# A change to a kernel

A Trainium2 kernel in raw Bass. Each change is traced through the code before it is run; then its result is given, and at the end why.

## The inputs

From the reference program:

~~~python
D_MODEL = 1024
BATCH = 1
SEQ = 256
DEPTH = 2
HEAD_DIM = 64
ROPE_THETA = 10000.0
Q_BLOCK = 128
MLA_HEADS = 4
MLA_NOPE = 64
MLA_ROPE = 32
MLA_V = 64
MLA_Q_LORA = 256
MLA_KV_LORA = 128
MOBA_HEADS = 6
MOBA_BLOCK = 256
MOBA_TOPK = 3
MOBA_Q_CHUNK = 32
DIL_HEADS = 6
DIL_PAIRS = ((128, 1), (512, 4), (2048, 16))
MLA_W = MLA_HEADS * MLA_V
MOBA_W = MOBA_HEADS * HEAD_DIM
DIL_W = DIL_HEADS * HEAD_DIM
MIX_W = MLA_W + MOBA_W + DIL_W
SPLITS = (MLA_Q_LORA, MLA_KV_LORA, MLA_ROPE, 3 * MOBA_W, 3 * DIL_W)
N_IN = sum(SPLITS)
N_EXPERTS = 64
N_GROUPS = 8
EXP_PER_GROUP = N_EXPERTS // N_GROUPS
TOP_K = 2
D_EXPERT = 256
MOE_BLOCK = 128
ALPHA = (2 * DEPTH) ** 0.25
BETA = (8 * DEPTH) ** -0.25
LN_EPS = 1e-5
RMS_EPS = 1e-6
kernel_name = "hymba_mla_moba_dilated_grouped_moe"
_drawn_inputs = setup_inputs
def setup_inputs(seed: int = 0) -> dict:
    key = jax.random.key(seed)
    ks = jax.random.split(key, 17)
    def nrm(k, shape, scale):
        return jax.random.normal(k, shape, jnp.float32) * scale
    x = nrm(ks[0], (BATCH, SEQ, D_MODEL), 1.0)
    col = jnp.concatenate([
        jnp.ones((MLA_Q_LORA + MLA_KV_LORA + MLA_ROPE + 2 * MOBA_W,), jnp.float32),
        jnp.full((MOBA_W,), BETA, jnp.float32),
        jnp.ones((2 * DIL_W,), jnp.float32),
        jnp.full((DIL_W,), BETA, jnp.float32)])
    w_in = nrm(ks[1], (DEPTH, D_MODEL, N_IN), D_MODEL ** -0.5) * col
    mla_q_norm = 1.0 + nrm(ks[2], (DEPTH, MLA_Q_LORA), 0.02)
    mla_w_uq = nrm(ks[3], (DEPTH, MLA_Q_LORA, MLA_HEADS * (MLA_NOPE + MLA_ROPE)), MLA_Q_LORA ** -0.5)
    mla_kv_norm = 1.0 + nrm(ks[4], (DEPTH, MLA_KV_LORA), 0.02)
    kv_col = jnp.tile(jnp.concatenate([jnp.ones((MLA_NOPE,), jnp.float32), jnp.full((MLA_V,), BETA, jnp.float32)]), MLA_HEADS)
    mla_w_ukv = nrm(ks[5], (DEPTH, MLA_KV_LORA, MLA_HEADS * (MLA_NOPE + MLA_V)), MLA_KV_LORA ** -0.5) * kv_col
    w_out = nrm(ks[6], (DEPTH, MIX_W, D_MODEL), MIX_W ** -0.5 * BETA)
    ln1_g = 1.0 + nrm(ks[7], (DEPTH, D_MODEL), 0.02)
    ln1_b = nrm(ks[8], (DEPTH, D_MODEL), 0.02)
    router_w = nrm(ks[9], (D_MODEL, N_EXPERTS), D_MODEL ** -0.5)
    router_b = nrm(ks[10], (N_EXPERTS,), 0.01)
    moe_w1 = nrm(ks[11], (DEPTH, N_EXPERTS, D_MODEL, D_EXPERT), D_MODEL ** -0.5)
    moe_w3 = nrm(ks[12], (DEPTH, N_EXPERTS, D_MODEL, D_EXPERT), D_MODEL ** -0.5)
    moe_w2 = nrm(ks[13], (DEPTH, N_EXPERTS, D_EXPERT, D_MODEL), D_EXPERT ** -0.5 * BETA)
    ln2_g = 1.0 + nrm(ks[14], (DEPTH, D_MODEL), 0.02)
    ln2_b = nrm(ks[15], (DEPTH, D_MODEL), 0.02)
    return {"x": x, "w_in": w_in, "mla_q_norm": mla_q_norm, "mla_w_uq": mla_w_uq,
            "mla_kv_norm": mla_kv_norm, "mla_w_ukv": mla_w_ukv, "w_out": w_out,
            "ln1_g": ln1_g, "ln1_b": ln1_b, "router_w": router_w, "router_b": router_b,
            "moe_w1": moe_w1, "moe_w3": moe_w3, "moe_w2": moe_w2,
            "ln2_g": ln2_g, "ln2_b": ln2_b}
def setup_inputs(seed=0):
    import zlib
    import numpy as np
    out = dict(_drawn_inputs(seed))
    spreads = {}
    factors = {'mla_q_norm': 8.0, 'mla_kv_norm': 8.0}
    for name, (base, spread) in spreads.items():
        noise = np.random.default_rng([zlib.crc32(name.encode()), seed]).standard_normal(out[name].shape)
        drawn = base * np.exp(spread * noise) if base else spread * noise
        out[name] = __import__('jax').numpy.asarray(drawn.astype(out[name].dtype))
    for name, factor in factors.items():
        out[name] = (out[name] * factor).astype(out[name].dtype)
    return out
~~~

## The kernel

This version passes the check below. Parts that the changes do not touch are left out, as marked.

~~~python
import numpy as np
DEPTH, SEQ, DM = 2, 256, 1024
P = 128
NT = SEQ // P
ROPE_THETA = 10000.0
MLA_HEADS, NOPE, ROPE, VDIM = 4, 64, 32, 64
Q_LORA, KV_LORA = 256, 128
HEADS, HD = 6, 64
GW = HEADS * HD
N_IN = Q_LORA + KV_LORA + ROPE + 6 * GW
QK = NOPE + ROPE
DC = DM // P
NE, NG, EPG, FE, TOP_K = 64, 8, 8, 256, 2
BLK = 32
NB = P // BLK
# ... lines 16 to 23 left out
W13, W2 = 2 * DC * FE, 2 * DM
# ... lines 25 to 28 left out
LAST_COLS = ((0, 512), (512, 768), (768, 1024))
DIL_PAIRS = ((128, 1), (512, 4), (2048, 16))
def shape_constants():
    parts = {}
    r = np.arange(P)
    parts["ident"] = np.eye(P)
    parts["before"] = (r[:, None] < r[None, :])
    parts["ones"] = np.ones((P, P))
    parts["fold"] = (r[:, None] % BLK == np.arange(BLK)[None, :])
    parts["slot"] = np.broadcast_to(1 + np.arange(BLK), (P, BLK))
    for name, dim in (("64", HD), ("32", ROPE)):
        inv = np.float32(ROPE_THETA) ** (-np.arange(0, dim, 2, dtype=np.float32) / np.float32(dim))
        ang = np.arange(SEQ, dtype=np.float32)[:, None] * inv.astype(np.float32)[None, :]
        for fn, v in (("cos", np.cos(ang)), ("sin", np.sin(ang)), ("nsin", -np.sin(ang))):
            parts[fn + name] = v.reshape(NT, P, dim // 2).transpose(1, 0, 2).reshape(P, -1)
    q = np.broadcast_to(r[:, None] + P, (P, SEQ))
    k = np.broadcast_to(np.arange(SEQ), (P, SEQ))
# ... lines 46 to 56 left out
def program(nc, a, consts, const_at, out):
# ... lines 58 to 72 left out
    with ctx:
# ... lines 74 to 76 left out
        x = sb("x", NT * DM)[:, :].rearrange("p (t d) -> p t d", t=NT)
# ... lines 78 to 80 left out
        w2_even = sb("w2_even", NB * W2)
        w13_mem = sb("w13_odd", NB * W13)
        w2_mem = sb("w2_odd", NB * W2)
# ... lines 84 to 86 left out
        def w2_views(mem):
            return [mem[:, k * W2:(k + 1) * W2].rearrange("p (c d) -> p c d", c=2) for k in range(NB)]
        def pair_views(mem):
            return [mem[:, q * 2 * W2:(q + 1) * 2 * W2].rearrange("p (c d) -> p c d", c=4) for q in range(NB // 2)]
        w2_pairs = [pair_views(w2_even), pair_views(w2_mem)]
        w13_slots = [w13_views(w13_even), w13_views(w13_mem)]
        w2_slots = [w2_views(w2_even), w2_views(w2_mem)]
# ... lines 94 to 105 left out
        within(w2_even)
# ... lines 107 to 114 left out
        q1, k1 = [part(3 * SEQ).rearrange("p (i t) -> p i t", i=3) for i in range(2)]
# ... lines 116 to 119 left out
        at[1] = 3 * W13
        qaT, kaT, q0, k0 = [part(3 * SEQ).rearrange("p (i t) -> p i t", i=3) for i in range(4)]
# ... lines 122 to 127 stand in the diff
        oT = w2_mem[:, W2:2 * W2].rearrange("p (c t) -> p c t", c=DC)
        zb = moe_mem[:, 2 * DM:3 * DM], moe_mem[:, DM:2 * DM]
        seed_mem = moe_mem[:, DM:2 * DM].rearrange("p (c t) -> p c t", c=DC)
# ... lines 131 to 134 left out
        ckvT = part(SEQ)
# ... lines 136 to 138 left out
        assert at[1] <= 3 * W2
        at[1] = 3 * W2
        cqT = part(2 * SEQ).rearrange("p (c t) -> p c t", c=2)
# ... lines 142 to 150 left out
        hT_mem = partial[:, 1, 0:2 * P]
        hT = hT_mem.rearrange("p (c s) -> p c s", c=2)
        hT_pair = hT_mem.rearrange("p (c s) -> p c s", c=4)
        y_rows = moe_mem[:, 2 * 2 * FE:2 * 2 * FE + DM]
        stretch_diag = [chosen[:, t, :] for t in range(NT)]
        by_tensor = ((0, 0, 1), (0, 1, 2), (1, 0, 3))
# ... lines 157 to 168 left out
        assert at[1] <= DM
        def const(name, lo=0, hi=None):
            o, n = const_at[name]
            return CT[:, o + lo:o + (n if hi is None else hi)]
        ident = const("ident")
# ... lines 174 to 189 left out
        bank = [ctx.enter_context(nc.psum_tensor(f"bank{i}", [P, 512], F)) for i in range(8)]
# ... lines 191 to 196 left out
        class Signal:
            def __init__(self, name, per_layer=0, start=0):
                self.sem, self.per_layer = ctx.enter_context(nc.semaphore(name)), per_layer
                self.start = start
# ... lines 201 to 204 left out
        stored = Signal("stored")
        quarter_in = [Signal(f"block_0_quarter_{q}_in", 16) for q in range(2)]
# ... lines 207 to 213 stand in the diff
        x_ready = Signal("x_ready", 4)
        xT_psum, xT_dve, xT_act = Signal("xT_psum", 9), Signal("xT_dve", 3), Signal("xT_act", 8)
# ... lines 216 to 235 left out
        picked, rank_psum, routed = Signal("picked", 2), Signal("rank_psum", 3), Signal("routed", 1)
        chosen_first = Signal("first_tile_chosen", 1)
# ... lines 238 to 244 stand in the diff
        gated_ok, scT_psum, scT_sb = Signal("gated_ok"), Signal("scT_psum"), Signal("scT_sb")
        hT_psum, hT_sb = Signal("hT_psum"), Signal("hT_sb")
        y2_psum, y2_dve, y2_act, y_added = (
            Signal("y2_psum", start=2), Signal("y2_dve"), Signal("y2_act"), Signal("y_added", start=NT))
        pool_step = Signal("pool_step", POOL_STEPS)
        w2_last_in = [[Signal(f"w2_last_part{i}_row{c}_in", 16) for c in range(2)] for i in range(3)]
# ... lines 251 to 258 left out
        def after(eng, l, sig, n):
            eng.wait_ge(sig.sem, l * sig.per_layer + (n + sig.start))
        def plain(eng):
            eng.sem_inc(passed.sem, 1)
        def batches_before(eng, base):
            return eng.snap(base, min_val=0, max_val=DEPTH * BATCHES * MAX_ROUNDS)
        def start_batches(eng, base, l):
            after(eng, l, routed, 1)
            plain(eng)
            m = eng.value_load(iters[0:1, 0:1], min_val=BATCHES - 2, max_val=BATCHES * MAX_ROUNDS - 2)
            return m, batches_before(eng, base)
        def load_ln(eng, l):
            for j, v in enumerate("gb"):
                eng.dma_start(ln2_gb[:, j, :], a[f"ln2_{v}"][l].partition_broadcast(P)).then_inc(ln_in.sem, 16)
        block = ctx.enter_context(nc.Block())
        @block.sync
        def _(sp):
            sp.dma_start(x[:, 0, :], x_in[:, 0, :]).then_inc(x_loaded[0].sem, 16)
            base = sp.alloc_register("sp_batches")
            sp.reg_mov(base, 0)
            for l in range(DEPTH):
# ... lines 280 to 302 left out
                b0 = batches_before(sp, base)
                sp.wait_ge(part_psum.sem, b0 * NB + (part_psum.start - NB))
# ... lines 305 to 309 left out
                if l:
                    sp.wait_ge(part_psum.sem, b0 * NB + (part_psum.start - 1))
                    load_ln(sp, l - 1)
                sp.wait_ge(y2_psum.sem, b0 + y2_psum.start)
                def load_latent(to, source, dims):
                    sp.dma_start(to.rearrange("p (h d) -> p h d", h=MLA_HEADS),
# ... lines 316 to 332 left out
                for v, name in enumerate(("ln1_g", "ln1_b")):
# ... lines 334 to 336 left out
                    sp.dma_start(n2_cols[:, v, :].rearrange("p (h c) -> p h c", h=2),
                                 a[("ln2_g", "ln2_b")[v]].rearrange("l (h p c) -> l p h c", h=2, c=4)[l]
# ... lines 339 to 368 left out
                m, b0 = start_batches(sp, base, l)
                def load_first(j, back, e, parity, last=False, by_matrix=False):
                    for k in range(NB):
# ... lines 372 to 374 left out
                        sp.wait_ge(part_psum.sem, (b0 + j) * NB + (part_psum.start + k + 1 - back))
                        plain(sp)
                        load_w13(e, k, parity, last, (1,) if by_matrix and k == 0 else (0, 1))
                def load_batch(j, back, e, parity, last=False):
                    load_first(j, back, e, parity, last)
                    sp.wait_ge(y2_psum.sem, (b0 + j) + (y2_psum.start + 1 - back // NB))
                    plain(sp)
                load_first(2, 2 * NB, 2, 0, by_matrix=True)
                sp.wait_ge(y2_psum.sem, b0 + (2 + y2_psum.start + 1 - 2))
                plain(sp)
# ... lines 385 to 392 left out
                load_batch(m, 2 * NB, BATCHES - 2, 0)
# ... lines 394 to 400 stand in the diff
                                     ).then_inc(sigs[c].sem, 16)
                if l == DEPTH - 1:
                    sp.wait_ge(part_psum.sem, (b0 + m) * NB + (part_psum.start + 2 * NB - 1))
                    load_ln(sp, l)
                sp.reg_add(base, base, m + 2)
# ... lines 406 to 411 left out
        def _(pool):
# ... lines 413 to 416 left out
            for l in range(DEPTH):
                def powers(i, lo, n):
                    after(pool, l, pow_in, i + 1)
                    nc.gpsimd.tensor_tensor(rstd[:, lo:lo + n], ms[:, lo:lo + n], const("minus_half", 0, n),
# ... lines 421 to 452 left out
        def _(pe):
            for sig in (part_psum, y2_psum, y_added):
                pe.sem_inc(sig.sem, sig.start)
            base = pe.alloc_register("pe_batches")
            pe.reg_mov(base, 0)
            mm = nc.tensor.matmul
            def keep_warm(n, where=bank[3]):
                for i in range(n):
                    mm(where[:, 0:P], ident, ident, start=True, stop=True)
            pe.wait_ge(warm_set.sem, 1)
            for i in range(12):
# ... lines 464 to 469 stand in the diff
                    for h in range(2):
# ... lines 471 to 475 left out
                        for c in range(4):
                            to = bank[2 * h + c // 2] if l and t == 0 else bank[2 * t + h]
                            last = nc.tensor.transpose(to[:, c * P:(c + 1) * P], xh[:, c, :], ident)
                        last.then_inc(xT_psum.sem, 1)
                def transpose_z(t, q, to):
                    zc = zb[t][:, q * 256:(q + 1) * 256].rearrange("p (d c) -> p c d", c=2)
                    for c in range(2):
                        last = nc.tensor.transpose(to[:, c * P:(c + 1) * P], zc[:, c, :], ident)
# ... lines 484 to 492 left out
                def project_latents(t):
                    n = IN_COLS[0][1]
                    for c in range(DC):
# ... lines 496 to 506 left out
                        last = mm(bank[t][:, 0:n], xT[:, c, t * P:(t + 1) * P], w_blk[0][:, c, :],
# ... lines 508 to 510 left out
                def product(to, rows, weights, fresh):
                    for c in range(DC // 2):
                        last = mm(to[:, 0:GW], rows[:, c, :], weights[:, c, :], start=fresh and c == 0,
# ... lines 514 to 522 left out
                def product_2(p):
                    if p == 1:
                        after(pe, l, comb, 3)
                    elif p == 2:
# ... lines 527 to 552 left out
                def turn(i):
# ... lines 554 to 556 left out
                    for pair in range(3):
                        last = nc.tensor.transpose(turn_bank[i][:, pair * P:(pair + 1) * P],
                                                   roped[i % 2][:, pair * P:(pair + 1) * P], ident)
                    last.then_inc(ropT_psum.sem, 1)
                def latent_scores():
                    after(pe, l, comb, 7)
                    after(pe, l, upT_sb, 2)
                    for q_cols, k_cols in ((slice(0, P), slice(0, P)), (slice(P, SEQ), slice(0, SEQ))):
                        out_cols = slice(q_cols.start, q_cols.start + k_cols.stop)
                        for h in range(MLA_HEADS):
                            rows = slice(64 * (h % 2), 64 * (h % 2) + 64)
                            mm(score_bank[h][:, out_cols], qaT[rows, h // 2, q_cols], kaT[rows, h // 2, k_cols],
# ... lines 569 to 743 left out
                def route(t, chunks, copied):
# ... lines 745 to 747 left out
                    for c in chunks:
                        last = mm(bank[0][:, t * NE:(t + 1) * NE], xT[:, c, t * P:(t + 1) * P], router[:, c, :],
# ... lines 750 to 752 left out
                def turn_rows(t):
                    for c in range(DC):
                        last = nc.tensor.transpose(Y[t][c // 4][:, c % 4 * P:(c % 4 + 1) * P], xc[:, t, c, :], ident)
                    last.then_inc(seed_psum.sem, 1)
                def seed_rows(t):
                    for c in range(DC):
                        for h in range(2):
                            rows = slice(64 * h, 64 * h + 64)
                            last = mm(Y[t][h].rearrange("p (d c) -> p c d", c=DC)[:, c, :], seed_mem[rows, c, :],
                                      ident[rows, rows], start=c == 0, stop=True, skip_group_check=True)
# ... lines 763 to 781 left out
                mm(rank[:, 0:NE], const("before"), key[:, 0, :], start=True, stop=True,
                   skip_group_check=True)
                mm(rank[:, NE:2 * NE], const("ones"), key[:, 0, :], start=True, stop=False, skip_group_check=True
# ... lines 785 to 794 left out
                def gather_first(t):
                    for c in range(DC):
                        if c == 6:
                            after(pe, l, *((routed, 1) if t else (z_lin, 2)))
                        last = mm(first_bank[c // 2][:, c % 2 * P:(c % 2 + 1) * P], xc[:, t, c, :], chosen[:, t, :],
                                  start=t == 0 and c in (0, 2), stop=t == 1, skip_group_check=True)
                        if t == 1 and c % 2:
                            last.then_inc((gathered[0], first_mid, first_late, gathered[1])[c // 2].sem, 1)
# ... lines 803 to 806 left out
                keep_warm(7, bank[7])
                after(pe, l, picked, 2)
                mm(rank[:, NE:2 * NE], const("before"), key[:, 1, :], start=False, stop=True,
                   skip_group_check=True).then_inc(rank_psum.sem, 1)
                for t in range(NT):
                    last = mm(bank[0][:, 2 * NE:3 * NE], const("ones"), key[:, t, :], start=False, stop=t == 1,
                              skip_group_check=True)
                last.then_inc(rank_psum.sem, 1)
                keep_warm(2, bank[7])
                after(pe, l, n_ready, 2)
                pe.wait_ge(chosen_ok.sem, batches_before(pe, base) + 1)
                gather_first(1)
                def gather(b):
                    pe.wait_ge(chosen_ok.sem, b + 1)
                    for c in range(DC):
                        for t in range(NT):
                            last = mm(bank[2 + c // 4][:, c % 4 * P:(c % 4 + 1) * P], xc[:, t, c, :],
                                      chosen[:, t, :], start=t == 0, stop=t == 1)
                        if c % 4 == 3:
                            last.then_inc(gathered[c // 4].sem, 1)
                def up_gate(j, parity, k):
                    b = b0 + (j + parity)
                    pe.wait_ge(w13_in[parity][k].sem, (b0 + j) * 16 + (32 - 16 * l * (parity and k == NB - 1)))
# ... lines 830 to 832 left out
                    for c in range(DC):
# ... lines 834 to 836 left out
                        last = mm(bank[k % 2][BLK * q:BLK * (q + 1), :], xg[:, c, BLK * k:BLK * (k + 1)],
                                  w[:, :, c, :], start=c < 4, stop=c >= 4)
                    last.then_inc(part_psum.sem, 1)
                def first_up_gate():
# ... lines 841 to 853 stand in the diff
                                  start=c < 4, stop=c >= 4, skip_group_check=True)
                    last.then_inc(gate_first.sem, 1)
                    for c in range(DC):
                        q = c % 4
                        last = mm(bank[2][BLK * q:BLK * (q + 1), FE:2 * FE], xg[:, c, 0:BLK], w[:, 1, c, :],
                                  start=False, stop=c >= 4, skip_group_check=True)
                    last.then_inc(part_psum.sem, 1)
                def up_or_gate(m_, to):
                    for c in range(DC):
                        q = c % 4
                        last = mm(to[BLK * q:BLK * (q + 1), 0:FE], xg[:, c, BLK * (NB - 1):BLK * NB],
                                  w13_slots[1][NB - 1][:, m_, c, :], start=c < 4, stop=c >= 4)
                    return last
                def fold(to, cols):
                    for k in range(NB):
                        last = mm(to[BLK * k:BLK * (k + 1), 0:cols.stop - cols.start], const("fold"), partial[:, k, cols],
                                  start=True, stop=True)
                    return last
                def turn_gated(to):
# ... lines 873 to 883 stand in the diff
                    pe.wait_ge(hn_ok.sem, b + 1)
                    for c in range(4):
                        for z in range(2):
                            last = mm(bank[1][64 * z:64 * z + 64, SEQ + 64 * c:SEQ + 64 * c + 64],
                                      hn[:, 64 * c:64 * c + 64], slots_of[z], start=True, stop=True)
                    last.then_inc(hT_psum.sem, 1)
                    pe.wait_ge(hT_sb.sem, b + 1)
                def down_pairs(j, parity):
                    for k in (0, 2):
                        pe.wait_ge(w2_in[parity][k].sem, (b0 + j) * 8 + (16 - 16 * l * parity))
                    plain(pe)
                    for h in range(2):
                        for c in range(4):
                            for k in range(NB):
                                q, z = k // 2, k % 2
                                rows = slice(64 * z, 64 * z + 64)
                                last = mm(bank[2 + h][BLK * k:BLK * (k + 1), :], hT_pair[rows, c, BLK * q:BLK * (q + 1)],
                                          w2_pairs[parity][q][rows, c, 512 * h:512 * h + 512], start=c == 0, stop=c == 3)
                    last.then_inc(y2_psum.sem, 1)
                def down(parity, c, lo, hi, to):
                    for k in range(NB):
                        last = mm(to[BLK * k:BLK * (k + 1), 0:hi - lo], hT[:, c, BLK * k:BLK * (k + 1)],
                                  w2_slots[parity][k][:, c, lo:hi], start=c == 0, stop=c == 1)
                    return last
                def add_rows(t, lo, hi):
                    h = lo // 512
                    return mm(Y[t][h][:, lo - 512 * h:hi - 512 * h], scatter[:, t * P:(t + 1) * P], y_rows[:, lo:hi],
                              start=False, stop=True, skip_group_check=True)
                def all_down(j, parity):
                    pe.wait_ge(w2_in[parity][0].sem, (b0 + j) * 8 + (16 - 16 * l * parity))
                    pe.wait_ge(w2_in[parity][2].sem, (b0 + j) * 8 + (16 - 16 * l * parity))
# ... lines 915 to 919 left out
                    last.then_inc(y2_psum.sem, 1)
# ... lines 921 to 924 left out
                def first_batch():
# ... lines 926 to 932 left out
                    pe.wait_ge(part_dve.sem, b0 * 2 + 2)
                    pe.wait_ge(part_act.sem, b0 * 2 + 2)
                    fold(bank[0], slice(0, 2 * FE)).then_inc(gu_psum.sem, 1)
                    pe.wait_ge(gated_ok.sem, b0 + 1)
                    turn_gated(bank[1])
                    pe.wait_ge(scT_sb.sem, b0 + 1)
                    turn_hidden(b0)
# ... lines 940 to 943 left out
                    pe.wait_ge(y2_dve.sem, b0 + 1)
                    pe.wait_ge(y2_act.sem, b0 + 1)
                    gather(b0 + 1)
                    add_all()
                def batch(j, parity, pairs=True):
                    b = b0 + (j + parity)
                    pe.wait_ge(xg_dve.sem, b + 1)
# ... lines 951 to 959 left out
                    (turn_hidden_pairs if pairs else turn_hidden)(b)
                    pe.wait_ge(xg_dve.sem, b + 2)
# ... lines 962 to 966 left out
                def last_batch(j):
                    b = b0 + (j + 1)
                    pe.wait_ge(xg_dve.sem, b + 1)
# ... lines 970 to 973 left out
                    keep_warm(2, bank[2])
# ... lines 975 to 977 left out
                    keep_warm(2, bank[2])
# ... lines 979 to 981 left out
                    pe.wait_ge(w13_in[1][NB - 1].sem, (b0 + j) * 16 + (16 - 16 * l))
                    up_or_gate(1, bank[2]).then_inc(part_psum.sem, 1)
# ... lines 984 to 991 stand in the diff
                    after(pe, l, w2_last_in[0][1], 16)
                    down(1, 1, *first, bank[2]).then_inc(y2_part.sem, 1)
                    after(pe, l, w2_last_in[1][0], 16)
# ... lines 995 to 998 left out
                    after(pe, l, w2_last_in[1][1], 16)
                    down(1, 1, *third, bank[3]).then_inc(y2_part.sem, 1)
                    after(pe, l, w2_last_in[2][0], 16)
# ... lines 1002 to 1005 left out
                    after(pe, l, w2_last_in[2][1], 16)
                    down(1, 1, *fourth, bank[0]).then_inc(y2_psum.sem, 1)
# ... lines 1008 to 1011 left out
                m, b0 = start_batches(pe, base, l)
# ... lines 1013 to 1018 left out
                last_batch(m)
# ... lines 1020 to 1028 stand in the diff
                mm(bank[i][:, :], stretch_diag[t], x[:, t, h * 512:(h + 1) * 512], start=False, stop=True
                   ).then_inc(out_psum.sem, 1)
        @block.vector
        def _(v):
            base = v.alloc_register("dve_batches")
            v.reg_mov(base, 0)
# ... lines 1035 to 1042 left out
            for l in range(DEPTH):
# ... lines 1044 to 1060 left out
                def finish_rows(t):
                    after(v, l, xT_psum, 2 * t + 2)
                    after(v, l - 1, ln_in, 32)
                    for v_, op in ((0, ALU.mult), (1, ALU.add)):
                        for h in range(2):
                            cols = slice(h * 512, (h + 1) * 512)
                            last = tt(x[:, t, cols], x[:, t, cols], ln2_gb[:, v_, cols], op)
# ... lines 1068 to 1076 left out
                def tables(dim, t, heads):
                    h = dim // 2
                    cos, sin, nsin = (const(f"{f}{dim}", t * h, (t + 1) * h) for f in ("cos", "sin", "nsin"))
# ... lines 1080 to 1083 left out
                def combine(n, p, need, copies, to, one, other):
                    after(v, l, prod, 7 * p + need)
                    after(v, l, copied, 3 * p + copies)
                    signal(tt(to, one, other[:, 0:GW], ALU.add), comb, 4 * p + n)
# ... lines 1088 to 1100 left out
                def weight_sum(p, n):
# ... lines 1102 to 1107 left out
                    elif n == 2:
                        ins = tt(t_sum[p][1], b11, t_sum[p][0], ALU.subtract)
                    elif n == 3:
# ... lines 1111 to 1120 left out
                def squares(t):
                    after(v, l, h_act, t + 1)
                    for i, (o, n) in enumerate(((0, Q_LORA), (Q_LORA, KV_LORA))):
# ... lines 1124 to 1164 left out
                def mask(n):
# ... lines 1166 to 1170 left out
                    for t, (lo, hi) in enumerate(((0, P), (P, SK))):
                        last = nc.vector.tensor_tensor_reduce(
                            out=probs[n % PROBS][:, lo:hi], in0=score_bank[n if n < MLA_HEADS else n % 2][:, lo:hi],
                            in1=const(mask, P if t == 0 else 0, SEQ),
# ... lines 1175 to 1177 left out
                def scale_probs(n):
                    after(v, l, e_done, n + 1)
                    link(nc.vector.reciprocal(inv_sum[:, 2 * n:2 * n + 2], row_sum[:, 2 * n:2 * n + 2]))
                    for t, (lo, hi) in enumerate(((0, P), (P, SK))):
                        last = ts(probs[n % PROBS][:, lo:hi], probs[n % PROBS][:, lo:hi],
# ... lines 1183 to 1238 left out
                stt(out=router, in0=bank[7][:, 0:NE].unsqueeze(1).broadcast_to([P, DC, NE]), scalar=-1.0 / DM, in1=router,
# ... lines 1240 to 1254 left out
                def scores(t):
                    after(v, l, pow_out, 2 + t)
                    link(ts(shift[:, t:t + 1], mean_var[:, t, 0:1], rstd[:, 4 + t:5 + t], -1.0, ALU.mult, ALU.mult))
                    after(v, l, z_psum, t + 1)
# ... lines 1259 to 1264 stand in the diff
                    link(tt(sbias[:, t, :], sg[:, t, :], router_bias, ALU.add))
                    for g in range(NG):
                        last = nc.vector.max(top8[:, t, g, :], sbias[:, t, g * EPG:(g + 1) * EPG])
                    link(last)
                def select(t):
# ... lines 1270 to 1275 left out
                    link(nc.vector.max(find_mem[:, 0:8], v1[:, t, :]))
                    link(nc.vector.match_replace(ew[:, t, :], find_two, v1[:, t, :], BIG))
# ... lines 1278 to 1286 stand in the diff
                    return tt(chosen[:, t, :].rearrange("p (k s) -> p k s", k=NB),
                              const("slot").unsqueeze(1).broadcast_to([P, NB, BLK]), here, ALU.is_equal)
# ... lines 1289 to 1306 left out
                def copy_gathered(g):
                    v.wait_ge(gathered[0].sem, g + 1)
# ... lines 1309 to 1311 left out
                    last.then_inc(xg_dve.sem, 1)
# ... lines 1313 to 1324 left out
                link(add_quarter(2))
# ... lines 1326 to 1334 stand in the diff
                after(v, l, rank_psum, 3)
                link(nc.vector.tensor_reduce(red[:, 0:1], bank[0][:, 2 * NE:3 * NE], X, ALU.max))
# ... lines 1337 to 1353 stand in the diff
                    def choose_next():
                        v.wait_ge(gathered[1].sem, b + 1)
                        choose(e_next, b + 1)
                    if not last_of_all and not first:
                        choose_next()
                    for k in (0, 2):
# ... lines 1360 to 1366 stand in the diff
                    gate_in, up = bank[0][:, 0:FE], bank[3][:, 0:FE] if last_of_all else bank[0][:, FE:2 * FE]
                    stt(out=eg, in0=eg, scalar=1.0, in1=gate_in, op0=ALU.add, op1=ALU.mult).then_inc(dve_batch_step.sem, 1)
                    v.wait_ge(dve_batch_step.sem, b + 1)
                    if last_of_all:
# ... lines 1371 to 1375 left out
                        stt(out=hn, in0=eg, scalar=0.5, in1=up, op0=ALU.mult, op1=ALU.mult).then_inc(hn_ok.sem, 1)
# ... lines 1377 to 1383 stand in the diff
                            last = ts(seed_mem[:, c, :], Y[1][1][:, (c - 4) * P:(c - 3) * P], g_cols[:, 0, c:c + 1],
                                      g_cols[:, 1, c:c + 1], ALU.mult, ALU.add)
                        last.then_inc(seed_dve.sem, 1)
                    if not last_of_all:
                        v.wait_ge(scT_psum.sem, b + 1)
                        weigh(e_next, b + 1)
                    if last_of_all:
                        after(v, l, y2_part, 1)
                    else:
                        v.wait_ge(y2_psum.sem, b + (y2_psum.start + 1))
# ... lines 1394 to 1404 left out
                v.reg_add(base, base, m + 2)
                b1 = batches_before(v, base)
# ... lines 1407 to 1410 left out
                def part_sums(t, i):
                    lo, hi = LAST_COLS[i]
                    h = lo // 512
                    return nc.vector.bn_stats(stats[:, t, i, :], Y[t][h][:, lo - 512 * h:hi - 512 * h])
# ... lines 1415 to 1425 left out
                if l < DEPTH - 1:
                    deviation(0)
                moments(1, 7, LN_EPS / ALPHA ** 2, 3)
                if l < DEPTH - 1:
                    deviation(1)
                else:
                    after(v, l, ln_in, 32)
                    for t in range(NT):
                        for h in range(2):
                            cols = slice(h * 512, (h + 1) * 512)
                            stt(out=x[:, t, cols], in0=Y[t][h][:, :], scalar=mean_var[:, t, 0:1], in1=ln2_gb[:, 0, cols],
# ... lines 1437 to 1439 left out
                    stt(out=x[:, 1, 512:], in0=x[:, 1, 512:], scalar=rstd[:, 7:8], in1=ln2_gb[:, 1, 512:],
                        op0=ALU.mult, op1=ALU.add).then_inc(out_dve.sem, 1)
        @block.scalar
        def _(act):
            base = act.alloc_register("act_batches")
            act.reg_mov(base, 0)
# ... lines 1446 to 1451 left out
            for l in range(DEPTH):
# ... lines 1453 to 1484 left out
                def exps(n):
                    after(act, l, s_masked, n + 1)
                    for t, (lo, hi) in enumerate(((0, P), (P, SK))):
                        c = 2 * n + t
                        last = fn(probs[n % PROBS][:, lo:hi], probs[n % PROBS][:, lo:hi], ACT.Exp,
# ... lines 1490 to 1497 left out
                def take_output(i):
                    after(act, l, o_psum, i + 1)
                    copy(oT[:, i, :], o_bank[:, 0:SEQ]).then_inc(o_sb.sem, 1)
# ... lines 1501 to 1511 left out
                for c in range(2):
                    fn(cqT[:, c, :], bank[4][:, c * SEQ:(c + 1) * SEQ], ACT.Identity, scale=g_q[:, c:c + 1])
                fn(ckvT, bank[5][:, 0:SEQ], ACT.Identity, scale=g_kv).then_inc(cT_sb.sem, 1)
# ... lines 1515 to 1527 left out
                for i, dst in enumerate((qaT, kaT)):
# ... lines 1529 to 1532 left out
                    copy(dst[:, 2, :], bank[6 + i][:, 0:SEQ]).then_inc(upT_sb.sem, 1)
# ... lines 1534 to 1577 left out
                    copy(xT[:, 2 * q:2 * q + 2, P:2 * P],
                         (bank[3], bank[7])[q - 2][:, 0:256].rearrange("p (c t) -> p c t", c=2)).then_inc(xT_act.sem, 1)
# ... lines 1580 to 1586 stand in the diff
                        last = fn(xg[:, c, :], bank[3][:, (c - 4) * P:(c - 3) * P], ACT.Identity,
                                  scale=g_cols[:, 0, c:c + 1], bias=g_cols[:, 1, c:c + 1])
                    last.then_inc(xg_act.sem, 1)
# ... lines 1590 to 1601 stand in the diff
                def squash():
                    return fn(eg, bank[0][:, 0:FE], ACT.Tanh, scale=0.5).then_inc(eg_ok.sem, 1)
                def copy_scatter(b, source):
                    act.wait_ge(scT_psum.sem, b + 1)
                    copy(scatter, source[:, 0:SEQ]).then_inc(scT_sb.sem, 1)
                def batch(j, first=False):
                    b = b0 + j
# ... lines 1609 to 1617 left out
                    act.wait_ge(y2_psum.sem, b + (y2_psum.start + 1))
# ... lines 1619 to 1623 left out
                def last_batch(j):
                    b = b0 + j
# ... lines 1626 to 1633 left out
                    (lo, hi), (end, _) = LAST_COLS[1:]
                    after(act, l, y2_part, 2)
                    copy(y_rows[:, lo:hi], bank[3][:, 0:hi - lo]).then_inc(y_third_sb.sem, 1)
                    act.wait_ge(y2_psum.sem, b + (y2_psum.start + 1))
                    copy(y_rows[:, end:], bank[0][:, 0:DM - end]).then_inc(y2_act.sem, 1)
# ... lines 1639 to 1643 left out
                act.reg_add(base, base, m + 2)
                if l < DEPTH - 1:
                    normalise(l, 0)
            for t in range(NT):
                after(act, DEPTH - 1, pow_out, 4 + t)
                fn(stretch_diag[t], ident, ACT.Identity, scale=rstd[:, 6 + t:7 + t]).then_inc(stretch_ok.sem, 1)
            for n, (t, h, i) in enumerate(by_tensor):
                act.wait_ge(out_psum.sem, n + 1)
                copy(x[:, t, h * 512:(h + 1) * 512], bank[i][:, :]).then_inc(out_act.sem, 1)
def kernel(**inputs):
# ... lines 1654 to 1662 left out
    shape = (1, SEQ, DM)
# ... lines 1664 to 1667 left out
~~~

## The check

Each version is built for the chip and then run in the instruction-level simulator with its race detector on. The run must end, and the outputs must be finite and agree with the reference within bounds. A version can fail by a data race, a semaphore race, a deadlock, NaN or inf, wrong values, a read of memory that it has not written, or a refusal by the build. The simulator fills memory that was never written with NaN and refuses most reads of bytes that still belong to an earlier tile.

## Change 1, to the kernel above

~~~diff
--- before.py
+++ after.py
@@ -122,6 +122,7 @@
         qT, kT = (q0, q1), (k0, k1)
         va = part(NT * MLA_HEADS * VDIM).rearrange("p (t h d) -> p t h d", t=NT, h=MLA_HEADS)
         s3 = s_part()
+        ln2_b_row = w2_even[0:1, 2 * W2:2 * W2 + DM]
         ln2_gb = w2_even[:, 3 * W2:3 * W2 + 2 * DM].rearrange("p (v d) -> p v d", v=2)
         within(w2_mem)
         xT = part(DC * SEQ).rearrange("p (c t) -> p c t", c=DC)
@@ -207,7 +208,7 @@
         block_in = [Signal(f"block_{b}_in", (32 if b else 16)) for b in range(7)]
         w_out_in = [Signal(f"w_out_half{h}_in", 16) for h in range(2)]
         mla_w_in = Signal("mla_weights_in", 8 * 16)
-        ln_in = Signal("ln2_scales_in", 2 * 16)
+        ln_in, b_row_in = Signal("ln2_scales_in", 2 * 16), Signal("ln2_b_row_in")
         w13_in = [[Signal(f"w13_{parity}_in{k}") for k in range(NB)] for parity in ("even", "odd")]
         w2_in = [[Signal(f"w2_{parity}_in{k}") for k in range(NB)] for parity in ("even", "odd")]
         small_set, warm_set = Signal("small_set"), Signal("warm_set")
@@ -238,7 +239,7 @@
         chosen_ok, xg_dve, xg_act = Signal("chosen_ok"), Signal("xg_dve"), Signal("xg_act")
         gate_first = Signal("first_gate_matrix_used", 1)
         first_mid, first_late = Signal("first_batch_mid", 1), Signal("first_batch_late", 1)
-        first_begin_sb, first_mid_sb = Signal("first_batch_begin_sb", 1), Signal("first_batch_mid_sb", 1)
+        first_dve, first_act = Signal("first_columns_dve", 3), Signal("first_columns_act", 3)
         gathered = Signal("gathered_first_half"), Signal("gathered_second_half")
         part_psum, part_dve, part_act = Signal("part_psum", start=2 * NB), Signal("part_dve"), Signal("part_act")
         gu_psum, eg_ok, hn_ok = Signal("gu_psum"), Signal("eg_ok"), Signal("hn_ok")
@@ -394,7 +395,11 @@
                 load_w2_pairs(BATCHES - 2, 0)
                 load_batch(m, NB, BATCHES - 1, 1, True)
                 last = l * NE + (BATCHES - 1) * NB
-                for sigs, (lo, hi) in zip(w2_last_in, LAST_COLS):
+                for i, (sigs, (lo, hi)) in enumerate(zip(w2_last_in, LAST_COLS)):
+                    if l == DEPTH - 1 and i == 2:
+                        sp.wait_ge(y2_psum.sem, (b0 + m) + (y2_psum.start + 1))
+                        plain(sp)
+                        sp.dma_start(ln2_b_row, a["ln2_b"][l:l + 1, :]).then_inc(b_row_in.sem, 16)
                     for c in range(2):
                         sp.dma_start(w2_mem[:, :].rearrange("p (k c d) -> p c k d", k=NB, c=2)[:, c, :, lo:hi],
                                      w2[last:last + NB].rearrange("e p (c d) -> p c e d", c=2)[:, c, :, lo:hi]
@@ -464,6 +469,9 @@
                 mm(bank[7][:, 0:P], moe_mem[:, 0:P], moe_mem[:, 0:P], start=True, stop=True)
             pe.wait_ge(ident_in.sem, 16)
             xc = x.rearrange("p t (c d) -> p t c d", c=DC)
+            def offset(n):
+                t, h, i = by_tensor[n]
+                mm(bank[i][:, :], const("ones")[0:1, :], ln2_b_row[:, h * 512:(h + 1) * 512], start=True, stop=False)
             slots_of = [ident.rearrange("p (q z s) -> p z q s", q=2, z=2)[:, z] for z in range(2)]
             for l in range(DEPTH):
                 def transpose_x(t):
@@ -841,13 +849,11 @@
                     pe.wait_ge(w13_in[0][0].sem, b0 * 16 + 32)
                     w = w13_slots[0][0]
                     for c in range(DC):
-                        if c == 0:
-                            after(pe, l, first_begin_sb, 1)
-                        elif c == 2:
-                            after(pe, l, first_mid_sb, 1)
-                        elif c == 4:
+                        if c in (0, 2, 4):
+                            after(pe, l, first_dve, c // 2 + 1)
+                            after(pe, l, first_act, c // 2 + 1)
+                        elif c == 6:
                             pe.wait_ge(xg_dve.sem, b0 + 1)
-                        elif c == 6:
                             pe.wait_ge(xg_act.sem, b0 + 1)
                         q = c % 4
                         last = mm(bank[2][BLK * q:BLK * (q + 1), 0:FE], xg[:, c, 0:BLK], w[:, 0, c, :],
@@ -873,11 +879,11 @@
                     for t in range(NT):
                         last = nc.tensor.transpose(to[:, t * P:(t + 1) * P], gated[:, t, :], ident)
                     last.then_inc(scT_psum.sem, 1)
-                def turn_hidden(b):
+                def turn_hidden(b, to=bank[1]):
                     hc = hn.rearrange("p (f c) -> p c f", c=2)
                     pe.wait_ge(hn_ok.sem, b + 1)
                     for c in range(2):
-                        last = nc.tensor.transpose(bank[1][:, SEQ + c * P:SEQ + (c + 1) * P], hc[:, c, :], ident)
+                        last = nc.tensor.transpose(to[:, SEQ + c * P:SEQ + (c + 1) * P], hc[:, c, :], ident)
                     last.then_inc(hT_psum.sem, 1)
                     pe.wait_ge(hT_sb.sem, b + 1)
                 def turn_hidden_pairs(b):
@@ -984,8 +990,12 @@
                     pe.wait_ge(scT_sb.sem, b + 1)
                     pe.wait_ge(part_act.sem, b * 2 + 2)
                     fold(bank[3], slice(FE, 2 * FE)).then_inc(gu_psum.sem, 1)
-                    keep_warm(3, bank[2])
-                    turn_hidden(b)
+                    if l == DEPTH - 1:
+                        pe.wait_ge(b_row_in.sem, 16)
+                        offset(0)
+                    else:
+                        keep_warm(3, bank[2])
+                    turn_hidden(b, bank[0])
                     first, third, fourth = LAST_COLS
                     after(pe, l, w2_last_in[0][0], 16)
                     down(1, 0, *first, bank[2])
@@ -1020,9 +1030,8 @@
                 if l < DEPTH - 1:
                     keep_warm(9)
                 pe.reg_add(base, base, m + 2)
-            after(pe, DEPTH - 1, ln_in, 32)
-            for t, h, i in by_tensor:
-                mm(bank[i][:, :], ident, ln2_gb[:, 1, h * 512:(h + 1) * 512], start=True, stop=False)
+            for n in (1, 2):
+                offset(n)
             for n, (t, h, i) in enumerate(by_tensor):
                 pe.wait_ge(stretch_ok.sem, t + 1)
                 pe.wait_ge(centered.sem, n + 1)
@@ -1259,6 +1268,8 @@
                     after(v, l, logit_bias_ok, 1)
                     signal(stt(out=ez[:, t, :], in0=bank[0][:, t * NE:(t + 1) * NE], scalar=rstd[:, 4 + t:5 + t],
                                in1=logit_bias, op0=ALU.mult, op1=ALU.add), z_lin, t + 1)
+                    if t == 1:
+                        scale_gates(0)
                     after(v, l, z_exp, t + 1)
                     link(ts(ez[:, t, :], ez[:, t, :], 1.0, None, ALU.add))
                     link(nc.vector.reciprocal(sg[:, t, :], ez[:, t, :]))
@@ -1278,9 +1289,10 @@
                     signal(ts(key[:, t, :], ew[:, t, :], BIG, None, ALU.is_equal), picked, t + 1)
                 def weigh_scores(t):
                     link(tt(gate[:, t, :], sg[:, t, :], key[:, t, :], ALU.mult))
-                def weights(t):
+                def sum_inverse(t):
                     link(nc.vector.tensor_reduce(red[:, 2 + t:3 + t], gate[:, t, :], X, ALU.add))
                     link(nc.vector.reciprocal(red[:, 4 + t:5 + t], red[:, 2 + t:3 + t]))
+                def scale_gates(t):
                     link(ts(gate[:, t, :], gate[:, t, :], red[:, 4 + t:5 + t], 1.0 / ALPHA, ALU.mult, ALU.mult))
                 def choose_tile(e, t):
                     here = pos[:, t, bass.ds(e * NB, NB)].unsqueeze(2).broadcast_to([P, NB, BLK])
@@ -1326,9 +1338,10 @@
                 link(add_quarter(3))
                 moments(1, 5, LN_EPS, 3)
                 weigh_scores(0)
-                weights(0)
+                sum_inverse(0)
                 scores(1)
                 select(1)
+                weigh_scores(1)
                 b0 = batches_before(v, base)
                 place(1).then_inc(chosen_ok.sem, 1)
                 v.wait_ge(chosen_ok.sem, b0 + 1)
@@ -1337,17 +1350,18 @@
                 link(ts(v1[:, 0, 0:MAX_ROUNDS - 1], const("thresholds"), red[:, 0:1], None, ALU.is_lt))
                 link(nc.vector.tensor_reduce(red[:, 1:2], v1[:, 0, 0:MAX_ROUNDS - 1], X, ALU.add))
                 signal(ts(iters[:, :], red[:, 1:2], float(BATCHES), float(BATCHES - 2), ALU.mult, ALU.add), routed, 1)
-                weigh_scores(1)
                 after(v, l, cols_in, 96)
                 def scale_first(c):
                     return ts(xg[:, c, :], first_bank[c // 2][:, c % 2 * P:(c % 2 + 1) * P], g_cols[:, 0, c:c + 1],
                               g_cols[:, 1, c:c + 1], ALU.mult, ALU.add)
                 v.wait_ge(gathered[0].sem, b0 + 1)
-                scale_first(0)
-                scale_first(1).then_inc(first_begin_sb.sem, 1)
+                scale_first(0).then_inc(first_dve.sem, 1)
+                after(v, l, first_mid, 1)
+                scale_first(2).then_inc(first_dve.sem, 1)
                 after(v, l, first_late, 1)
-                scale_first(4)
-                scale_first(5).then_inc(xg_dve.sem, 1)
+                scale_first(4).then_inc(first_dve.sem, 1)
+                v.wait_ge(gathered[1].sem, b0 + 1)
+                scale_first(6).then_inc(xg_dve.sem, 1)
                 m, b0 = start_batches(v, base, l)
                 def batch(j, last_of_all, e_next, first=False, pairs=False):
                     b = b0 + j
@@ -1360,7 +1374,8 @@
                         v.wait_ge(part_psum.sem, b * NB + (part_psum.start + k + 1))
                         nc.vector.tensor_copy(partial[:, k, :], bank[2 if first and k == 0 else 0][:, :]).then_inc(part_dve.sem, 1)
                         if first and k == 0:
-                            weights(1)
+                            sum_inverse(1)
+                            scale_gates(1)
                             weigh(0, b)
                             choose_next()
                     v.wait_ge(eg_ok.sem, b + 1)
@@ -1377,7 +1392,7 @@
                     if not last_of_all and not first:
                         copy_gathered(b + 1)
                     v.wait_ge(hT_psum.sem, b + 1)
-                    nc.vector.tensor_copy(hT_mem, bank[1][:, SEQ:2 * SEQ]).then_inc(hT_sb.sem, 1)
+                    nc.vector.tensor_copy(hT_mem, bank[0 if last_of_all else 1][:, SEQ:2 * SEQ]).then_inc(hT_sb.sem, 1)
                     if first:
                         after(v, l, seed_psum, 2)
                         for c in range(4, DC):
@@ -1580,7 +1595,7 @@
                 route(1)
                 after(act, l, cols_in, 96)
                 seeds(0, range(DC))
-                m, b0 = start_batches(act, base, l)
+                b0 = batches_before(act, base)
                 def copy_gathered(g):
                     act.wait_ge(gathered[1].sem, g + 1)
                     for c in range(4, DC):
@@ -1590,12 +1605,15 @@
                 def scale_first(c):
                     return fn(xg[:, c, :], first_bank[c // 2][:, c % 2 * P:(c % 2 + 1) * P], ACT.Identity,
                               scale=g_cols[:, 0, c:c + 1], bias=g_cols[:, 1, c:c + 1])
+                act.wait_ge(gathered[0].sem, b0 + 1)
+                scale_first(1).then_inc(first_act.sem, 1)
                 after(act, l, first_mid, 1)
-                scale_first(2)
-                scale_first(3).then_inc(first_mid_sb.sem, 1)
+                scale_first(3).then_inc(first_act.sem, 1)
+                after(act, l, first_late, 1)
+                scale_first(5).then_inc(first_act.sem, 1)
                 act.wait_ge(gathered[1].sem, b0 + 1)
-                scale_first(6)
                 scale_first(7).then_inc(xg_act.sem, 1)
+                m, b0 = start_batches(act, base, l)
                 def copy_partial(b, k):
                     act.wait_ge(part_psum.sem, b * NB + (part_psum.start + k + 1))
                     copy(partial[:, k, :], bank[k % 2][:, :]).then_inc(part_act.sem, 1)
~~~

### Trace

1. The hunks in order.
 - `ln2_b_row` names partition 0 of `w2_even`, columns 2*W2 to 2*W2+DM.
 - `b_row_in` is a new semaphore.
 - `first_dve` and `first_act`, three per layer, replace `first_begin_sb` and `first_mid_sb`.
 - SP loads the row once, before the third pair of last w2 loads.
 - PE gets `offset(n)`, a one-row matmul into `bank[i]`.
 - `first_up_gate` gets new waits.
 - `turn_hidden` takes a bank, and the last batch uses bank[0]; DVE's `hT_mem` copy follows it.
 - The closing offsets lose the `ln_in` wait.
 - DVE splits `weights` into `sum_inverse` and `scale_gates`, and moves `weigh_scores(1)`.
 - DVE takes even and ACT odd first columns of `xg`.
 - ACT's `start_batches` moves after its columns.

2. Row bytes. W2 = 2*1024 = 2048, so the row is columns 4096 to 5119, inside slot 2 of the even w2 memory; `ln2_gb` begins at 6144, so the two are disjoint. Does the DMA overwrite weights in use? SP waits `y2_psum` at (b0+m)+3. With start 2 and one increment per batch, batch 0 brings b0+3, and batch m, the last even one, brings b0+m+3. That batch waited on `w2_in` before its matmuls, so both the old DMA and the PE reads are over. Attention views of `w2_even` have no later layer. The matmul increment marks completion, as the Trainium skill's PSUM page states for engine-attached updates.

3. Is there a cycle? PE waits `b_row_in` at 16 inside the last batch. SP needs batch m's `y2_psum` for it, which PE raises before `last_batch(m)`. The w2_last loads ahead of it need batch m-1, through `load_batch(m, NB, ..., 1, True)`, whose wait is (b0+m)+2. The third pair of loads also follows the new wait, and PE needs it only later. The semaphore rises once in the whole run, so 16 is exact.

4. `offset` operands: stationary [1, 128] ones, moving [1, 512], output [128, 512] fp32, one bank. Each output row gets 1*b, equal to the former identity times the broadcast b. Partition 0 serves both inputs. The DMA writes all 1024 columns and both halves h*512 lie inside. Ones were already used by the rank matmuls.

5. `by_tensor[0]` is (0, 0, 1), so `offset(0)` fills bank[1] early. Former users of bank[1]: partials k=1 and 3 read by ACT, covered by `part_act` at b*2+2 just above; a turned scatter matrix if it lay there, covered by `scT_sb` at b+1. The hidden transpose now goes to bank[0]. Does another printed start=True hit bank[1] before the stretch matmul? The downs use banks 2, 3 and 0, `keep_warm` at the end is skipped for the last layer, and `offset(1)`, `offset(2)` use banks 2 and 3. Lines 995 to 1011 are partly left out and cannot be tested. On the printed lines the accumulated offset survives.

6. bank[0] in the last batch holds the gate in columns 0 to 255, the hidden rows now in 256 to 511. PE waits `hn_ok` first; DVE reads gate_in before it writes `hn`, and DVE itself waited `eg_ok`, ACT's read of bank[0]. DVE reads the transposes after `hT_psum`, and PE waits `hT_sb` before the fourth down writes bank[0]. Reader and writer name the same bank when `last_of_all` matches `last_batch`. This holds for layer 0 as well.

7. Banks 2 and 3 for the closing offsets: removing `ln_in` removes only a DMA wait from PE, since the row has its own. The copies to `y_rows` out of banks 2 and 3 must precede the added rows on PE; those waits stand in left-out lines. DVE still waits `ln_in` before reading `ln2_gb`.

8. First columns, by hand. DVE: column 0 raises `first_dve` to 1, column 2 to 2, column 4 to 3, column 6 raises `xg_dve`. ACT: 1, 3, 5, then 7 raises `xg_act`. PE at c=0, 2, 4 waits both at 1, 2, 3, and at c=6 both xg signals: columns 0-1, 2-3, 4-5, 6-7. In layer 1 the base is 3 each, matching `per_layer`. Each column's producer wait is gathered[0], first_mid, first_late, gathered[1], raised after t=1's columns 1, 3, 5, 7.

9. Both engines now read `first_bank[c//2]` at once: DVE column 0 at 0:128, ACT column 1 at 128:256, both released by gathered[0], with no order between them. Formerly each pair belonged to one engine. The Trainium skill's PSUM page says colliding reads by ScalarE and VectorE of one bank and quadrant also raise the collision error on silicon. Is this a race for the check? The bytes are disjoint and both accesses are reads, so no data hazard exists; only a bank-level rule counting read against read would object. Whether the simulator's detector applies that rule to two readers is not settled by the code. This stays open as the main risk.

10. PE reusing these banks: `first_up_gate` writes bank[2] after `first_dve` and `first_act` at 1, so if the first pair lies there, both readers are covered; a later pair there would already have broken the earlier waits.

11. ACT loses the `routed` wait before its `xg` writes. Its gathered[0] wait implies PE's `gather_first(1)`, which waited `chosen_ok`, after DVE's place(1). `routed` still precedes c=6 on PE. `m` is loaded after `routed` and before its use in the batches; the local b0 comes from `base`, which is unchanged until the layer's end.

12. Gates: `scale_gates(0)` reads red[:, 4], linked by `sum_inverse(0)`, before `weigh(0, b)`. Links total six as before, per layer. `weigh_scores(1)` directly follows `signal(ts(key[:, 1, :]...), picked, 2)`. Is key complete? `signal` takes the count n, which only a wait on the same semaphore needs; its body is left out, but its uses read that way, and `combine` passes 4*p+n in the same manner. `sum_inverse(1)` and `scale_gates(1)` precede `weigh(0, b)`.

13. Weighing. Counts, slots and values agree everywhere printed. The riskiest access is the paired read of `first_bank` by DVE and ACT; only the fact that both are reads of disjoint columns closes it as a data race, and a strict bank rule would make it the first failure. The early bank[1] offset is held by `part_act` and `scT_sb`. The forecast is a pass, with a bank conflict as the chief alternative.

Verdict before the run: it passes the check (chance of passing: 69 in 100).

### Result

The version failed with a data race.

~~~text
PsumBankConflict: PSUM bank conflict (core 0): DVE READ(bank2) and the earlier Activation READ(bank2) both use PSUM bank 2, partitions 0-31, and nothing orders them: the earlier instruction is Activation instruction #106 and engine DVE is only synchronized with Activation instructions through #97.
Prior Instruction I-5599 : ACT Activation wait:S[gathered_first_half]>=R[Activation_tmp_5596] out=[dt.float32@moe_set+2176:[[4096, 128], [1, 128]]] in=[dt.float32@bank2_set+128:[[512, 128], [1, 128]], dt.float32@small_set+377:[[416, 128], [1, 1]], dt.float32@small_set+369:[[416, 128], [1, 1]], 0] func=ActivationFunctionType.Identity  update:S[first_columns_act]++1
Current Instruction I-4306 : DVE TensorScalarPtr wait:S[gathered_first_half]>=R[DVE_tmp_4292] out=[dt.float32@moe_set+2048:[[4096, 128], [1, 128]]] in=[dt.float32@bank2_set:[[512, 128], [1, 128]], dt.float32@small_set+368:[[416, 128], [1, 1]], dt.float32@small_set+376:[[416, 128], [1, 1]]] op0=AluOpType.mult reverse0=False op1=AluOpType.add reverse1=False apply_transpose=False is_tensor_scalar_addr=False is_scalar_tensor_tensor=False is_tensor_tensor_scan=False negate_second_output=False  update:S[first_columns_dve]++1
~~~

## Trying a fix

Step 9 found this fault. The current instruction is DVE's `scale_first(0)` on bank 2; the earlier one is ACT's `scale_first(1)`, Activation #106, while DVE is synchronized only through #97. A repair can order the two readers; making ACT wait for DVE's completed column, at all four pairs, keeps the new split.

~~~diff
--- before.py
+++ after.py
@@ -1607,10 +1607,14 @@
                               scale=g_cols[:, 0, c:c + 1], bias=g_cols[:, 1, c:c + 1])
                 act.wait_ge(gathered[0].sem, b0 + 1)
+                after(act, l, first_dve, 1)
                 scale_first(1).then_inc(first_act.sem, 1)
                 after(act, l, first_mid, 1)
+                after(act, l, first_dve, 2)
                 scale_first(3).then_inc(first_act.sem, 1)
                 after(act, l, first_late, 1)
+                after(act, l, first_dve, 3)
                 scale_first(5).then_inc(first_act.sem, 1)
                 act.wait_ge(gathered[1].sem, b0 + 1)
+                act.wait_ge(xg_dve.sem, b0 + 1)
                 scale_first(7).then_inc(xg_act.sem, 1)
                 m, b0 = start_batches(act, base, l)
~~~

Each odd column on ACT now follows DVE's even column of the same bank. DVE's next column is in another pair, whose bank is likely different, since PE already wrote later pairs while earlier ones were read. DVE never waits for ACT inside this chain, so no cycle appears, and the counts 1, 2, 3 and `b0 + 1` match what PE waits for. A second fault may still lie in the last batch, in the early `offset(0)` or the hidden rows in bank[0]. Chance of passing: 77 in 100.

The patched version passed the check.

The run confirms that ordering each pair's two readers clears the conflict and that no second fault showed; the version was not run on a chip. The patch cures the fault and keeps the even and odd split. It gives up the overlap of DVE and ACT within a pair. The waits at the three later pairs were not tested alone, and the definition of `first_bank` is left out. That the pairs lie in different banks is inferred: DVE's column 2 has no wait for ACT's column 1, and the check reported no conflict between them.

## Why change 1 failed

The deciding rule is the one the checker applies and the Trainium skill's PSUM page gives: two engines may not use one bank and quadrant at once, two reads included. Before the change each printed pair of first columns was read by one engine, whose queue ordered its two reads.

The page measured ScalarE reads against VectorE reads of one bank and quadrant raising `PSUM_COLLISION`, with colliding readers mostly getting wrong data.

The trace in hindsight. Step 9 went wrong at its end. It found the exact pair and cited the page's rule, but then wrote that "no data hazard exists", which the wrong data that the page measured contradicts. It asked "Is this a race for the check?" and left the answer as "not settled by the code". The result counts a PSUM bank conflict as a data race, which the check's list does not spell out. Step 13 then closed the matter by "both are reads of disjoint columns", which that rule rejects, though it kept a strict bank rule as the chief alternative.

Step 10 looked only at PE's later write to the banks. Step 8's counts hold, and the patched version keeps them, but they order PE after the readers, never one reader against the other. The trace named no second fault, and the patched version's run showed none.

To carry over. When two of TensorE, VectorE and ScalarE use the same 32-partition quadrant of one PSUM bank, look for a wait, or a chain of waits, that orders the two accesses with each other, even if both only read and their columns are disjoint; a common producer wait and a common consumer do not supply it.
